# A change to a kernel

A Trainium2 kernel in raw Bass. Each change is traced through the code before it is run; then its result is given, and at the end why.

## The inputs

From the reference program:

~~~python
D_MODEL = 1024
BATCH = 1
SEQ = 256
DEPTH = 2
MLA_HEADS = 8
MLA_NOPE = 64
MLA_ROPE = 32
MLA_V = 64
MLA_Q_RANK = 768
MLA_KV_RANK = 256
DSA_HEADS = 4
DSA_DIM = 64
IDX_HEADS = 8
IDX_DIM = 32
DSA_TOPK_MAX = 256
RET_HEADS = 4
RET_DK = 64
RET_DV = 64
RET_CHUNK = 128
D_FF = 4 * D_MODEL
ROPE_THETA = 10000.0
EPS = 1e-6
Q_BLOCK = 128
MIX_WIDTH = MLA_HEADS * MLA_V + DSA_HEADS * DSA_DIM + RET_HEADS * RET_DV
MLA_COLS = (MLA_Q_RANK, MLA_KV_RANK, MLA_ROPE)
DSA_COLS = (DSA_HEADS * DSA_DIM, DSA_DIM, DSA_DIM, IDX_HEADS * IDX_DIM, IDX_DIM, IDX_HEADS)
RET_COLS = (RET_HEADS * RET_DK, RET_HEADS * RET_DK, RET_HEADS * RET_DV, RET_HEADS * RET_DV)
SPLITS = MLA_COLS + DSA_COLS + RET_COLS
IN_WIDTH = sum(SPLITS)
DEPTH_2 = 1
ATT_PATTERNS = ((128, 1), (512, 4), (2048, 16))
N_ATT_GROUPS = 3
HEADS_PER_GROUP = 4
ATT_HEADS = N_ATT_GROUPS * HEADS_PER_GROUP
HEAD_DIM = 64
ATT_WIDTH = ATT_HEADS * HEAD_DIM
ATT_OUT_WIDTH = HEADS_PER_GROUP * HEAD_DIM
RWKV_HEADS = 8
def setup_inputs(seed=0):
    out = dict(first_inputs(seed))
    for name, value in second_inputs(seed + 1).items():
        if name != "x":
            out[name + "_2"] = value
    return out
def setup_inputs(seed=0):
    import zlib
    import numpy as np
    out = dict(_drawn_inputs(seed))
    spreads = {}
    factors = {'q_norm_gain_2': 3.31,
     'k_norm_gain_2': 5.541,
     'rwkv_ln_b_2': 4.073,
     'b_group_router_2': 56.13,
     'b_expert_router_2': 3.072}
    for name, (base, spread) in spreads.items():
        noise = np.random.default_rng([zlib.crc32(name.encode()), seed]).standard_normal(out[name].shape)
        drawn = base * np.exp(spread * noise) if base else spread * noise
        out[name] = jnp.asarray(drawn.astype(out[name].dtype))
    for name, factor in factors.items():
        out[name] = (out[name] * factor).astype(out[name].dtype)
    return out
~~~

## The kernel

This version passes the check below. Parts that the changes do not touch are left out, as marked.

~~~python
from contextlib import ExitStack
import numpy as np
import concourse.bass as bass
import concourse.mybir as mybir
from concourse.alu_op_type import AluOpType as ALU
F32 = mybir.dt.float32
F32R = mybir.dt.float32r
ACT = mybir.ActivationFunctionType
AX = mybir.AxisListType
def col_blocks(width):
    return [(c, min(512, width - c)) for c in range(0, width, 512)]
P = 128
SEQ, D = 256, 1024
T = SEQ // P
KD = D // P
# ... lines 16 to 21 left out
DSA_H, DSA_E = 4, 64
# ... lines 23 to 34 left out
GRP, HPG, ATT_E = 3, 4, 64
ATT_H = GRP * HPG
ATT_W = ATT_H * ATT_E
PATTERNS = ((128, 1), (512, 4), (2048, 16))
BUCKETS, REL_MAX = 32, 2048
RW_H, RW_E = 8, 64
RW_W = RW_H * RW_E
LORA_W, LORA_A, LORA_G = 64, 64, 160
C_R, C_K, C_V, C_XW, C_XA, C_XG, RW_IN = np.cumsum([0, RW_W, RW_W, RW_W, LORA_W, LORA_A, LORA_G]).tolist()
GN_EPS = 64e-5
GATE_W = 2 * D
EG, EPG, D_EXP = 4, 8, 512
NE = EG * EPG
PAIRS = RW_H // 2
DECAY_RATE = -float(np.exp(-0.5))
RW_BLOCKS, QKV_BLOCKS, GATE_BLOCKS = col_blocks(RW_IN), col_blocks(3 * ATT_W), col_blocks(GATE_W)
# ... lines 51 to 67 left out
        for stage, i, bank, eng in plan:
# ... lines 69 to 74 left out
class UnitView:
    def __init__(self, units, eng, psum, turn=None):
# ... lines 77 to 99 left out
    def wait_full(self, key):
        if self.U.u[key][0] > self.seen["full"]:
            self.seen["full"] = self.U.u[key][0]
            self.e.wait_ge(self.U.full, self.full_count(key))
        return self.bank(key)
    def emptied_by(self, key, ins, eng):
        n, bank, want, idx, _ = self.U.u[key]
# ... lines 107 to 118 left out
        for key, bank, eng in plan:
# ... lines 120 to 123 left out
        for key, bank, eng in plan:
# ... lines 125 to 128 left out
class RoundView:
# ... lines 130 to 141 left out
    def wait_full(self, key, ago=0):
        self.e.wait_ge(self.U.full, self.full_at(key, ago))
        return self.bank(key)
    def emptied_by(self, key, ins):
        ins.then_inc(self.U.read[self.U.u[key][2]], 1)
    def wait_emptied(self, key, ago=0):
        _, _, eng, idx, _ = self.U.u[key]
# ... lines 149 to 151 left out
        self.sem, self.per_turn = sem, per_turn
# ... lines 153 to 167 left out
class SplitWeights:
# ... lines 169 to 196 left out
    def wait_split_free(self, view, j, turn):
        ago, i = self.held_before(j, self.splits)
        unit = self.pieces[i][2]
# ... lines 200 to 203 left out
        elif ago:
            view.e.wait_ge(self.U.full, turn * self.U.n + self.U.u[unit][0])
        else:
            view.wait_full(unit)
def interleave(stage, n, banks, engs):
    return [(stage, i, banks[i % len(banks)], engs[i % len(engs)]) for i in range(n)]
GROUPS = [(True, t, (h, h + 2)) for t in range(T) for h in range(2)] + \
         [(False, t, tuple(range(h, h + 4 // (t + 1)))) for t in range(T) for h in range(0, MLA_H, 4 // (t + 1))]
N_DSA = 4
NG = len(GROUPS)
IDX_UNITS = [(t, (h, h + 4)) for t in range(T) for h in range(IDX_H // 2)]
RET_UNITS = [(t, s, h) for t, s in ((0, 0), (1, 0), (1, 1)) for h in range(2)]
def layer_plan():
    proj = interleave("proj", len(IN_BLOCKS) * T, (4, 5, 6, 7), "A")
    idx_scores = interleave("idxS", len(IDX_UNITS), (0, 1, 2, 3), "A")
    scores, turned, values = ({g: (m, g, bank(g), e) for g in range(NG)} for m, e, bank in (
# ... lines 220 to 223 left out
    plan = interleave("tr1", 4, (0, 1, 2, 3), "V")
# ... lines 225 to 254 left out
        p += ff1(b) + (ff2(b - 1) if b else [])
    return p + ff2(FFB - 1)
ATT_UNITS = [(t, h) for t in range(T) for h in range(HPG)]
NA = len(ATT_UNITS)
# ... lines 259 to 264 stand in the diff
def second_plan():
    plan = interleave("tr1", 4, (0, 1, 2, 3), "V")
    plan += interleave("rw", PROJ_RW, (4, 5, 6, 7), "VA")
    plan += interleave("bias", 1, (0,), "V")
    qkv = [(*unit[:3], "A" if unit[1] < 2 * T else unit[3]) for unit in interleave("qkv", PROJ_QKV, (1, 2, 3, 0), "VA")]
# ... lines 270 to 286 stand in the diff
    for t in range(T):
        for i in range(len(LEVELS)):
            for par in range(2):
                plan += [("X", (2 * t + par) * 8 + i, 4 * par + 3, "V"), ("TT", (2 * t + par) * 8 + i, 4 * par + 2, "A")]
# ... lines 291 to 339 left out
    for name, _, _ in pieces:
# ... lines 341 to 360 left out
    plan = []
# ... lines 362 to 380 left out
    before, mid = (i[:, None] <= i[None, :]), (i < P // 2)[:, None]
# ... lines 382 to 423 left out
def program(nc, io, out):
    tables = shape_tables()
    with ExitStack() as ctx:
        def sb(name, words, rows=P):
            return ctx.enter_context(nc.sbuf_tensor(name, [rows, words], F32))
        def sem(name):
            return ctx.enter_context(nc.semaphore(name))
# ... lines 431 to 476 left out
        hTs = sb("hTs", KD * SEQ)
# ... lines 478 to 492 left out
        def area(o, n):
            return arena1[:, o:o + n]
# ... lines 495 to 528 left out
        rstd_x, rstd_ff = stat[:, 92:94], stat[:, 94:96]
        def area(o, n):
            return arena2[:, o:o + n]
        qkv = area(0, T * 3 * ATT_W).rearrange("p (t w) -> p t w", t=T)
        pf = area(4608, T * RW_IN).rearrange("p (t w) -> p t w", t=T)
        gates = area(8256, T * GATE_W).rearrange("p (t w) -> p t w", t=T)
# ... lines 535 to 538 left out
        bufA, bufB, bufK, bufR, rw_g = (wide(12352 + 1024 * j) for j in range(5))
        prev = area(12352, T * RW_IN).rearrange("p (t w) -> p t w", t=T)
        mu = area(16000, RW_IN)
        vec = {n: area(17472 + RW_W * j, RW_W) for j, n in enumerate(("w0", "a0", "k_k", "k_a", "r_k", "ln_w", "ln_b"))}
# ... lines 543 to 545 left out
        lora_w = area(22592, 3 * RW_W).rearrange("p (j w) -> p j w", j=3)
        bias_m = area(24128, ATT_H * SEQ).rearrange("p (h k) -> p h k", h=ATT_H)
        bias_row = area(24128, 384)
        bias_tab = area(24512, ATT_H)
# ... lines 550 to 556 stand in the diff
        rwT = [area(1024 * j, 1024).rearrange("p (c s) -> p c s", c=PAIRS) for j in range(4)]
        core = [{n: area(21056 + 3584 * par + 512 * j, PAIRS * w).rearrange("p (c s) -> p c s", c=PAIRS)
                 for j, (n, w) in enumerate((("NT", P), ("T", HALF), ("TT", HALF), ("X", HALF), ("Mak", P), ("Mrb", P), ("Mrk", P)))}
                for par in range(2)]
# ... lines 561 to 588 left out
        kk_n, bonus, rw_mean, rw_var = (stat2[:, 48 + 16 * j:64 + 16 * j] for j in range(4))
        head_rows = lambda a, t: a[:, t * RW_H:(t + 1) * RW_H]
        sdec = stat2[:, 112:116]
# ... lines 592 to 602 left out
        LW = SplitWeights(layer_pieces(), LU, raw_loaded, sem("weights_hi"), {"P": sem("weights_lo_pool"), "V": sem("weights_lo_dve")},
# ... lines 604 to 640 left out
        prev_zero = sem("prev_zero")
        prev_loaded = sem("prev_loaded")
        pm_ready = sem("pm_ready")
        lora_in = sem("lora_in")
# ... lines 645 to 651 stand in the diff
        qk_ready = sem("qk_ready")
        att_max = sem("att_max")
        att_exp = sem("att_exp")
        att_inverse, att_normed = sem("att_inverse"), sem("att_normed")
        cum_exp, sdec_ready = sem("cum_exp"), sem("sdec_ready")
        scaled = sem("scaled")
# ... lines 658 to 675 left out
        last_loaded = [[sem(f"last_loaded{i}_{q_}") for q_ in range(parts - 1)] for i, parts in enumerate(LAST_PARTS)]
# ... lines 677 to 691 left out
        def second_slot(name):
            _, k, w = second_weight(name)
# ... lines 694 to 700 left out
        def piece_words(W, j):
            _, k, w = layer_weight(W.pieces[j][0], 0) if W is LW else second_piece(W.pieces[j][0])
# ... lines 703 to 719 left out
        def _(sp):
            sp.dma_start(shared_c[:], io["shared_c"]).then_inc(shared_loaded, 16)
            for l in range(DEPTH):
                for j, (name, _, _) in enumerate(LW.pieces):
                    LW.wait_raw_free(sp, j, l)
                    src, k, w = layer_weight(name, l)
                    sp.dma_start(LW.raw(j, k * w), src).then_inc(raw_loaded[j % RAWS], 16)
# ... lines 727 to 731 left out
            for j, (name, _, _) in enumerate(PW.pieces):
# ... lines 733 to 735 left out
                src, k, w = second_piece(name)
                sp.dma_start(PW.raw(j, k * w), src).then_inc(raw2_loaded[j % RAWS2], 16)
# ... lines 738 to 765 left out
            for name, _ in SW.blocks:
                s = SW.where[name][0]
                src, k, w = second_weight(name)
# ... lines 769 to 778 left out
            for load in loads:
# ... lines 780 to 793 left out
                else:
                    dst, src, s = first_turn[load[0]]
# ... lines 796 to 849 left out
        def transposes(pe, units, stage, src, js=range(4)):
# ... lines 851 to 858 left out
        def row_transposes(pe, units, key, src):
            bank = units.begin(key)
            for k in range(src.shape[1] // P):
                ins = pe.transpose(bank[:, k * P:(k + 1) * P], src[:, k * P:(k + 1) * P], ident)
            units.finish(key, ins)
        def token_major(pe, units, key, lhs, w, ks=None):
# ... lines 865 to 872 left out
        def _(pe):
            def split_products(W, units, h, weight, turn):
# ... lines 875 to 878 left out
                def arrived(name):
                    j = W.index[name]
                    _, k, w = weight(name)
# ... lines 882 to 905 left out
            with pe.Fori(0, DEPTH) as l:
# ... lines 907 to 927 left out
                def index_scores(units_of):
                    for i in units_of:
                        t, heads = IDX_UNITS[i]
# ... lines 931 to 936 left out
                def masked_bank(g):
                    dsa, t, heads = GROUPS[g]
# ... lines 939 to 943 left out
                def add_scores(g, j, bank):
                    dsa, t, heads = GROUPS[g]
# ... lines 946 to 966 left out
                def attend_values(g):
                    dsa, t, heads = GROUPS[g]
# ... lines 969 to 977 left out
                def turn_mix(j):
                    bank = units.begin(("mixT", j))
                    src = (mix_mla, mix_rest)[j // 2]
# ... lines 981 to 1044 left out
                for i in range(0, len(RET_UNITS), 2):
                    t, s, _ = RET_UNITS[i]
# ... lines 1047 to 1093 left out
                units.wait_emptied(("O", 2), ("O", 3))
# ... lines 1095 to 1097 left out
                for g in range(N_DSA, NG + 2):
# ... lines 1099 to 1115 left out
                    if g == NG + 1:
                        units.wait_emptied(*(("O", N_DSA + u) for u in (0, 2, 3)))
# ... lines 1118 to 1120 left out
                units.wait_emptied(*(("O", g) for g in range(NG)))
# ... lines 1122 to 1172 left out
                ff2(FFB - 1)
            units = UnitView(SU, pe, psum)
            def weights(name):
                s, i = SW.where[name]
# ... lines 1177 to 1189 stand in the diff
                pe.matmul(bank[:, c:c + 1], bufR[:, 0, c * P:(c + 1) * P], second("halves")[:, 1:2], start=True, stop=False)
                ins = pe.matmul(bank[:, c:c + 1], bufR[:, 1, c * P:(c + 1) * P], second("halves")[:, 0:1], start=False, stop=True)
                if c == PAIRS - 1:
                    units.finish(("sdec", 0), ins)
            def cumulate(j):
                bank = units.begin(("cum", j))
                units.finish(("cum", j), pe.matmul(bank, second(CUMS[j]), bufR[:, j // 2, :], start=True, stop=True))
# ... lines 1197 to 1216 left out
            for t in range(T):
                c = slice(t * P, (t + 1) * P)
                for j, r in enumerate((slice(0, LORA_W), slice(LORA_W, P))):
                    bank = units.begin(("lora", 3 * t + j))
                    units.finish(("lora", 3 * t + j), pe.matmul(bank, loraT[r, 0, c], lora_w[r, 0, :], start=True, stop=True))
# ... lines 1222 to 1229 stand in the diff
                for c in range(2):
                    for t in range(T):
# ... lines 1232 to 1237 stand in the diff
                banks = [units.begin(("S", 2 * p + u)) for u in range(2)]
                for g in range(GRP):
                    for u in range(2):
                        c, r = (g * HPG + ATT_UNITS[2 * p][1]) // 2, slice(ATT_E * u, ATT_E * (u + 1))
                        ins = pe.matmul(banks[u][:, g * nk:(g + 1) * nk], qT[r, c, t * P:(t + 1) * P], kT[r, c, 0:nk], start=True, stop=True)
                        if g == GRP - 1:
                            units.finish(("S", 2 * p + u), ins)
            def turn_attended(i):
                pe.wait_ge(att_normed, i + 1)
                for n, (unit, h) in enumerate(TURNED):
                    if unit == i:
                        bank = units.begin(("PT", n))
                        for c in range(GRP):
                            ins = pe.transpose(bank[:, c * P:(c + 1) * P], att_s[i % 4][:, (GRP * h + c) * P:(GRP * h + c + 1) * P], ident)
                        units.finish(("PT", n), ins)
            def value_pair(p):
                t, h0 = ATT_UNITS[2 * p]
                units.wait_emptied(*(("PT", n) for n, (i, _) in enumerate(TURNED) if i // 2 == p))
                bank = units.begin(("O", p))
                for g in range(GRP):
                    for s in range(t + 1):
# ... lines 1259 to 1265 stand in the diff
                for j in js:
                    t, src = j // 4, (bufA, bufB, bufK, bufR)[j % 4]
                    pe.wait_ge(scaled, t + 1)
# ... lines 1269 to 1286 stand in the diff
                units.wait_emptied(("O", 2 * t), ("O", 2 * t + 1))
                token_major(pe, units, ("yatt", u), lambda k: attT[:, k, t * P:(t + 1) * P], w[:, :, c * 512:(c + 1) * 512])
            def core_inputs(t, name):
                tok = slice(t * P, (t + 1) * P)
# ... lines 1291 to 1301 left out
            def core_diagonals(t):
                A, B = rwT[0:2]
# ... lines 1304 to 1318 left out
            units.wait_emptied(*(("rwT", j) for j in range(8)))
# ... lines 1320 to 1322 left out
            for t in range(T):
# ... lines 1324 to 1332 left out
                for i in range(len(LEVELS)):
# ... lines 1334 to 1340 left out
                    for par in range(2):
                        n, m = 2 * t + par, core[par]
                        units.wait_emptied(("X", 8 * n + i), ("TT", 8 * n + i))
# ... lines 1344 to 1616 left out
        def high_transposed(act, units, stage, gain, h, ready, js=range(4)):
            for j in js:
                bank = units.wait_full((stage, j))
                for kk in range(2):
                    k, g = 2 * j + kk, gain(2 * j + kk)
                    src = bank[:, kk * SEQ:(kk + 1) * SEQ]
                    ins = act.activation(h[:, 0, k, :], src, ACT.Copy, **({} if g is None else {"scale": g}))
                ins.then_inc(ready.sem, 1)
        def low_transposed(dve, units, stage, nth, gain, h, ready, turn, js=range(4), before=0):
            for i, j in enumerate(js):
                bank = units.wait_full((stage, j))
                ready.wait(dve, 4 * nth + before + i + 1, turn)
                for kk in range(2):
                    k, g = 2 * j + kk, gain(2 * j + kk)
                    src, hi, lo = bank[:, kk * SEQ:(kk + 1) * SEQ], h[:, 0, k, :].bitcast(F32), h[:, 1, k, :]
# ... lines 1632 to 1647 left out
        def _(act):
# ... lines 1649 to 1651 left out
            with act.Fori(0, DEPTH) as l:
# ... lines 1653 to 1672 left out
                def rectify(units_of):
                    for i in units_of:
                        t, heads = IDX_UNITS[i]
# ... lines 1676 to 1701 left out
                for t in range(T):
                    bank = units.wait_full(("dsaT", t))
                    act.activation(dsaT[:, 0:2, t * P:(t + 1) * P], bank[:, 0:2 * P].rearrange("p (c s) -> p c s", c=2), ACT.Copy,
                                   scale=DSA_E ** -0.5)
# ... lines 1706 to 1724 left out
                for t in range(T):
                    bank = units.wait_full(("proj", 5 * T + t))
                    act.activation(proj[:, t, C_RV:C_RG], bank[:, 0:C_RG - C_RV], ACT.Copy, scale=rstd_x[:, t:t + 1])
                    units.emptied_by(("proj", 5 * T + t), act.activation(proj[:, t, C_RG:IN_W], bank[:, C_RG - C_RV:IN_W - C_RV], ACT.Silu,
                                                                                           scale=rstd_x[:, t:t + 1]), "A")
# ... lines 1730 to 1757 left out
                act.activation(ret_rstd, ret_var, ACT.Sqrt, bias=eps_c, scale=1.0 / RET_E).then_inc(ret_std_ready.sem, 1)
# ... lines 1759 to 1795 left out
            def empty(key, dst, n, func=ACT.Copy, **scale):
                bank = units.wait_full(key)
                units.emptied_by(key, act.activation(dst, bank[:, 0:n], func, **scale), "A")
# ... lines 1799 to 1818 left out
            def lora_rows():
                act.wait_ge(pm_ready, 1)
                act.activation(pf[:, :, C_XG:RW_IN], pf[:, :, C_XG:RW_IN], ACT.Sigmoid)
                act.activation(pf[:, :, C_XW:C_XA], pf[:, :, C_XW:C_XA], ACT.Tanh).then_inc(lora_in, 1)
# ... lines 1823 to 1833 left out
                if b == len(QKV_BLOCKS) - 3:
                    lora_rows()
            for t in range(T):
                empty(("lora", 3 * t + 2), rw_g[:, t, :], RW_W)
# ... lines 1838 to 1852 stand in the diff
                    bank = units.wait_full(("qkT", j)).rearrange("p (n s) -> p n s", s=P)
                    units.emptied_by(("qkT", j), act.activation(dst.rearrange("p (n s) -> p n s", s=P), bank[:, :, ::-1], ACT.Copy), "A")
                else:
                    empty(("qkT", j), dst, 512)
            def exponentiate(i):
                n = GRP * (ATT_UNITS[i][0] + 1) * P
                act.wait_ge(att_max, i + 1)
                act.activation(att_s[i % 4][:, 0:n], att_s[i % 4][:, 0:n], ACT.Exp, scale=-1.0,
                               bias=rowmax[:, i % 4:i % 4 + 1], accum_out=rowsum[:, i % 4:i % 4 + 1])
# ... lines 1862 to 1896 stand in the diff
                        key, m = ("TT", 8 * (2 * t + par) + i), core[par]
                        if i < len(LEVELS):
                            empty(key, m["TT"].rearrange("p c s -> p (c s)"), PAIRS * HALF)
                        else:
                            bank = units.wait_full(key)[:, 0:PAIRS * HALF].rearrange("p (c s) -> p c s", c=PAIRS)
# ... lines 1902 to 1905 left out
                    if t == 1 and i == 3:
                        act.wait_ge(gn_ss, 1)
                        act.activation(head_rows(rw_var, 0), head_rows(rw_var, 0), ACT.Sqrt, bias=gn_eps_c, scale=1.0 / RW_E).then_inc(gn_std, 1)
# ... lines 1909 to 1920 left out
            act.activation(head_rows(rw_var, 1), head_rows(rw_var, 1), ACT.Sqrt, bias=gn_eps_c, scale=1.0 / RW_E).then_inc(gn_std, 1)
# ... lines 1922 to 1928 left out
            act.activation(rows_high[:, 0, :], x[:, 0, :], ACT.Copy, scale=rstd[:, 0:1]).then_inc(xn2_ready, 1)
# ... lines 1930 to 1932 left out
            act.activation(rows_high[:, 1, :], x[:, 1, :], ACT.Copy, scale=rstd[:, 1:2]).then_inc(xn2_ready, 1)
            act.wait_ge(route_max, 1)
            act.activation(ra[0][:, 0:T * EG], ra[0][:, 0:T * EG], ACT.Exp).then_inc(route_exp, 1)
            act.wait_ge(pair_diff, 1)
            act.activation(ra[5][:, 0:T], ra[5][:, 0:T], ACT.Exp).then_inc(pair_exp, 1)
# ... lines 1938 to 1941 left out
            act.activation(takeT[:].rearrange("p (t n) -> p t n", t=T), ident.unsqueeze(1).to_broadcast([P, T, P]), ACT.Copy,
                           scale=0.0).then_inc(y_zero, 1)
            act.wait_ge(turns_ready, 1)
            act.sem_inc(EU.read["A"], EU.cnt["A"])
            def high_rows(units, h, ago):
                for c in range(2):
                    bank = units.wait_full(("y", h, c), ago)
                    act.activation(y_parts[:, 0, c * 512:(c + 1) * 512], bank, ACT.Copy, scale=gate_slot).then_inc(y_high, 1)
            act.wait_ge(first_given, 1)
            bodies = act.value_load(turns_i[0:1, 0:1], min_val=TURNS // 2, max_val=TURNS // 2 * PASSES)
            with act.Fori(0, bodies) as body:
                units = RoundView(EU, act, psum, body)
                for h in range(2):
                    bank = units.wait_full(("gate", h))
# ... lines 1956 to 1987 left out
        def _(pool):
            pool.sem_inc(LW.lo["P"], len(LW.lo_order["P"]))
            pool.sem_inc(pool_started, 1)
            pool.wait_ge(x_loaded, 16)
            pool.sem_inc(x_done.sem, 2 * T)
# ... lines 1993 to 2021 left out
                    pool.memset(prev[0:1, 0, :], 0.0).then_inc(prev_zero, 1)
            for i in range(NA):
                n = GRP * (ATT_UNITS[i][0] + 1) * P
# ... lines 2025 to 2030 stand in the diff
                               pf[:, :, C_V:C_XW].rearrange("p t (h e) -> p t h e", e=RW_E),
                               bonus.rearrange("p (t h) -> p t h", t=T).unsqueeze(3).to_broadcast([P, T, RW_H, RW_E]),
                               ALU.mult).then_inc(bonus_v, 1)
# ... lines 2034 to 2037 left out
            pool.tensor_tensor(minus_state, zeros.unsqueeze(1).to_broadcast([P, PAIRS, P]), state, ALU.subtract).then_inc(state_ready, 1)
            flat, heads, squares = bufA[:, 0, :], rw_o[:, 0:RW_H, :], rw_sq[:, 0:RW_H, :]
# ... lines 2040 to 2043 left out
            pool.tensor_tensor(squares, heads, heads, ALU.mult).then_inc(first_squares, 1)
# ... lines 2045 to 2050 left out
            pool.tensor_tensor(flat, flat, rw_g[:, 0, :], ALU.mult).then_inc(first_o_ready, 1)
        @block.vector
        def _(dve):
# ... lines 2054 to 2056 left out
            dve.sem_inc(LW.lo["V"], len(LW.lo_order["V"]))
# ... lines 2058 to 2061 left out
            dve.tensor_tensor(gains2[:, 2 * KD:3 * KD], gains2[:, 2 * KD:3 * KD], gains2[:, 0:KD], ALU.mult).then_inc(gain_product, 1)
            for l in range(DEPTH):
# ... lines 2064 to 2109 left out
                def negative_max(g):
                    dsa, t, heads = GROUPS[g]
                    nk, nh = (t + 1) * P, len(heads)
                    bank = units.wait_full(("S", g))[:, 0:nh * nk].rearrange("p (h k) -> p h k", h=nh)
# ... lines 2114 to 2116 left out
                    dve.tensor_scalar(m, m, -1.0, None, ALU.mult).then_inc(rowmax_ready.sem, 1)
# ... lines 2118 to 2122 left out
                def attend_out(g):
                    dsa, t, heads = GROUPS[g]
                    bank, nh = units.wait_full(("O", g)), len(heads)
                    step = heads[1] - heads[0]
                    dst = (mix_rest if dsa else mix_mla)[:, t, 0:512].rearrange("p (h e) -> p h e", e=MLA_V)
                    units.emptied_by(("O", g), dve.tensor_tensor(
                        dst[:, heads[0]:heads[0] + step * (nh - 1) + 1:step, :],
                        bank[:, 0:nh * MLA_V].rearrange("p (h e) -> p h e", h=nh),
                        rinv[g % 3][:, 0:nh].unsqueeze(2).to_broadcast([P, nh, MLA_V]), ALU.mult), "V")
# ... lines 2132 to 2276 left out
            def channels(name):
                return vec[name].unsqueeze(1).to_broadcast([P, T, RW_W])
# ... lines 2279 to 2293 left out
            dve.tensor_tensor(rstd_x, rstd_x, rstd[:, 0:T], mul).then_inc(rstd2_ready, 1)
# ... lines 2295 to 2301 left out
            dve.sem_inc(bias_done, 1)
# ... lines 2303 to 2319 left out
            dve.tensor_tensor(pf[:, 1, :], pf[:, 1, :], prev[:, 1, :], add).then_inc(pm_ready, 1)
            for b, (c, w) in list(enumerate(QKV_BLOCKS))[2:]:
                bank = units.wait_full(("qkv", T * b))
                units.emptied_by(("qkv", T * b), dve.tensor_scalar(qkv[:, 0, c:c + w], bank[:, 0:w], rstd_x[:, 0:1], None, mul), "V")
            dve.wait_ge(vec_loaded, 16 * len(vec))
# ... lines 2325 to 2330 left out
            dve.sem_inc(wa_in, 1)
            r_, k_, v_ = (pf[:, :, c:c + RW_W] for c in (C_R, C_K, C_V))
            heads = lambda a: a.rearrange("p t (h e) -> p t h e", e=RW_E)
            hshape = [P, T, RW_H, RW_E]
            th = lambda a: a.rearrange("p (t h) -> p t h", t=T)
# ... lines 2336 to 2339 left out
            dve.tensor_reduce(th(kk_n), heads(bufK), AX.X, add).then_inc(kk_ss, 1)
            units.wait_emptied(*(("qkv", j) for j in range(PROJ_QKV)))
# ... lines 2342 to 2371 left out
            for t in range(T):
                dve.scalar_tensor_tensor(bufK[:, t, :], bufB[:, t, :], -1.0, vec["k_a"], add, mul)
            dve.drain()
            for t in range(T):
# ... lines 2376 to 2388 stand in the diff
                bank = units.bank(("cum", j))
                if CUMS[j] == "cum_excl":
                    units.emptied_by(("cum", j), dve.tensor_tensor(bufA[:, t, :], bank, bufA[:, t, :], mul), "V")
                else:
                    units.emptied_by(("cum", j), dve.tensor_tensor(bufR[:, t, :], bank, r_[:, t, :], mul), "V")
                    dve.tensor_tensor(bufB[:, t, :], bufB[:, t, :], bufK[:, t, :], mul)
                    dve.drain()
                    dve.tensor_tensor(bufK[:, t, :], bufK[:, t, :], k_[:, t, :], mul)
                    dve.drain()
                    dve.sem_inc(scaled, 1)
            def add_bias(i):
                t, hg = ATT_UNITS[i]
                nk = (t + 1) * P
                if i >= 4:
                    units.wait_full(("PT", max(n for n, (unit, _) in enumerate(TURNED) if unit == i - 4)))
                by_group = lambda a: a[:, 0:GRP * nk].rearrange("p (g k) -> p g k", g=GRP)
                bank = units.wait_full(("S", i))
                units.emptied_by(("S", i), dve.tensor_tensor_reduce(
                    by_group(att_s[i % 4]), by_group(bank), bias_m[:, hg:hg + (GRP - 1) * HPG + 1:HPG, SEQ - nk:SEQ],
                    -1.0, -TAKEN, add, ALU.min, rowmax[:, i % 4:i % 4 + 1]), "V")
                dve.drain()
                dve.sem_inc(att_max, 1)
            def invert_sums(i):
                dve.wait_ge(att_exp, i + 1)
                dve.reciprocal(rinv[0][:, i % 4:i % 4 + 1], rowsum[:, i % 4:i % 4 + 1]).then_inc(att_inverse, 1)
            def empty_values(p):
                t, k = ATT_UNITS[2 * p][0], ATT_UNITS[2 * p][1] // 2
                bank = units.wait_full(("O", p))
                units.emptied_by(("O", p), dve.tensor_copy(attT[:, k, t * P:(t + 1) * P], bank[:, 0:P][:, ::-1]), "V")
            def empty_turned_rw(j):
# ... lines 2419 to 2439 stand in the diff
                g = gates[:, t, c * 512:(c + 1) * 512]
                units.emptied_by(("yatt", u), dve.tensor_tensor(g, bank, g, mul), "V")
            def head_norm(t, step):
# ... lines 2443 to 2454 left out
                elif step == 2:
                    dve.tensor_reduce(var, sq, AX.X, add).then_inc(gn_ss, 1)
# ... lines 2457 to 2476 left out
            def first_variances():
                dve.wait_ge(first_squares, 1)
                dve.tensor_reduce(head_rows(rw_var, 0), rw_sq[:, 0:RW_H, :], AX.X, add).then_inc(gn_ss, 1)
# ... lines 2480 to 2485 stand in the diff
                dve.tensor_tensor(a, a, g, add).then_inc(mixed, 1)
            every = lambda table: table.unsqueeze(1).to_broadcast([P, PAIRS, table.shape[1]])
            over_pairs = lambda bank, w: bank[:, 0:PAIRS * w].rearrange("p (c s) -> p c s", c=PAIRS)
# ... lines 2489 to 2492 left out
                    units.emptied_by((name, 2 * t + par), dve.tensor_tensor(core[par][name], bank, every(mask), mul), "V")
# ... lines 2494 to 2498 left out
                for par in range(2):
                    dve.tensor_tensor(core[par]["T"], core[par]["T"], every(second("minus_level1")[:, HALF:P]), add).then_inc(core_start, 1)
                masked_inputs(t, "NT")
# ... lines 2502 to 2507 stand in the diff
                    for par in range(2):
                        key = ("X", 8 * (2 * t + par) + i)
                        bank = over_pairs(units.wait_full(key), HALF)
                        units.emptied_by(key, dve.tensor_tensor(core[par]["X"], bank, every(level), mul), "V")
                    for par in range(2):
                        key, a = ("T", 8 * (2 * t + par) + i), core[par]["T"]
                        units.emptied_by(key, dve.tensor_tensor(a, over_pairs(units.wait_full(key), HALF), a, add), "V")
# ... lines 2515 to 2539 left out
                    units.emptied_by(key, dve.tensor_copy(bufA[:, t, 4 * RW_E * i:4 * RW_E * (i + 1)], bank), "V")
                if t == 0:
                    bank = units.wait_full(("state", 0)).rearrange("p (c e) -> p c e", c=PAIRS)
                    dve.wait_ge(sdec_ready, 1)
# ... lines 2544 to 2550 left out
                    dve.sem_inc(state_made, 1)
# ... lines 2552 to 2556 left out
            dve.sem_inc(o_ready, 1)
# ... lines 2558 to 2562 left out
            def turned(u):
# ... lines 2564 to 2567 left out
            def inverse_root(t):
# ... lines 2569 to 2571 left out
                dve.sem_inc(rstd2_ready, 1)
# ... lines 2573 to 2676 left out
            dve.sem_inc(EU.read["V"], EU.cnt["V"] - len(GATHER_BANKS))
# ... lines 2678 to 2771 left out
~~~

## The check

Each version is built for the chip and then run in the instruction-level simulator with its race detector on. The run must end, and the outputs must be finite and agree with the reference within bounds. A version can fail by a data race, a semaphore race, a deadlock, NaN or inf, wrong values, a read of memory that it has not written, or a refusal by the build. The simulator fills memory that was never written with NaN and refuses most reads of bytes that still belong to an earlier tile.

## Change 1, to the kernel above

~~~diff
--- before.py
+++ after.py
@@ -259,6 +259,7 @@
 CUMS = ("cum_excl", "cum_incl") * T
 ATT_PAIRS = NA // 2
 TURNED = [(i, h) for i, (t, _) in enumerate(ATT_UNITS) for h in range(t + 1)]
+TURNED_AT = (4, 5, 3, 5, 3, 5, 0, 1, 4, 5, 0, 1)
 SDEC_AT = {(1, 1): 0, (2, 1): 1, (3, 0): 2, (3, 2): 3}
 CORE = [(t, par) for t in range(T) for par in range(2)]
 PROJ_RW, PROJ_QKV, PROJ_GATE = (T * len(b) for b in (RW_BLOCKS, QKV_BLOCKS, GATE_BLOCKS))
@@ -270,17 +271,13 @@
     plan += qkv[:-T] + interleave("loraT", T, (4, 5), "A") + qkv[-T:]
     plan += interleave("lora", 3 * T, (6, 7, 4, 5, 6, 7), "VVA")
     gate = interleave("gate", PROJ_GATE, (0, 1, 2, 3), "A")
-    plan += gate[:-T] + interleave("sdec", 1, (4,), "A") + gate[-T:]
-    plan += interleave("qkT", 6, (4, 5, 6, 7), "A")
-    scored = [("S", i, ((0, 2, 1, 3)[i] if t == 0 else ((0, 1), (2, 3))[i % 2]), "V") for i, (t, _) in enumerate(ATT_UNITS)]
-    turned = [("PT", n, (4, 5)[n % 2], "A") for n in range(len(TURNED))]
-    rwT = interleave("rwT", 8, (0, 1, 2, 3, 6, 4, 5, 1), "AV")
-    plan += scored[0:4] + [("cum", 0, 6, "V")]
-    for p in range(ATT_PAIRS):
-        plan += [unit for unit, (i, _) in zip(turned, TURNED) if i // 2 == p] + scored[2 * p + 4:2 * p + 6]
-        plan += [("cum", p + 1, 6, "V")] if p + 1 < ATT_PAIRS else rwT[:4]
-        plan += [("O", p, 7, "V")]
-    plan += rwT[4:]
+    scored = [("S", i, ((0, 6, 1, 7)[i] if t == 0 else ((0, 1), (6, 7))[i % 2]), "V") for i, (t, _) in enumerate(ATT_UNITS)]
+    turned = {i: [("PT", n, TURNED_AT[n], "A") for n, (unit, _) in enumerate(TURNED) if unit == i] for i in range(NA)}
+    cum, values = [("cum", j, (0, 4, 2, 4)[j], "V") for j in range(2 * T)], [("O", p, (3, 1, 1, 1)[p], "V") for p in range(ATT_PAIRS)]
+    rwT = interleave("rwT", 8, (2, 6, 7, 3, 0, 7, 2, 4), "AV")
+    plan += gate[:-T] + interleave("qkT", 6, (5, 6, 7, 0, 1, 5), "A") + scored[0:4] + interleave("sdec", 1, (4,), "A") + scored[4:6]
+    plan += turned[0] + gate[-T:] + cum[0:1] + turned[1] + cum[1:3] + turned[2] + scored[6:8] + turned[3] + values[0:1] + cum[3:4] + values[1:2]
+    plan += turned[4] + rwT[0:1] + turned[5] + rwT[1:4] + values[2:3] + rwT[4:5] + turned[6] + rwT[5:6] + turned[7] + rwT[6:8] + values[3:4]
     pair = lambda t, name, bank, eng, i=None: [(name, 2 * t + par if i is None else (2 * t + par) * 8 + i, 4 * par + bank, eng) for par in range(2)]
     starts = lambda t: pair(t, "N", 1, "V") + pair(t, "NT", 0, "V")
     plan += [("yatt", 0, 7, "V")] + starts(0) + [("yatt", 1, 7, "V")]
@@ -550,7 +547,8 @@
         qk_gain = area(24600, 2 * GRP * ATT_E).rearrange("p (j g e) -> p j g e", j=2, g=GRP)
         att_s = [area(27200 + 768 * b, 768) for b in range(4)]
         qk_sq = area(27200, T * ATT_W).rearrange("p (t w) -> p t w", t=T)
-        att_p = [area(30272, 768), area(18496, 768)]
+        att_p = [area(o, GRP * P) for o in (30272, 18496, 30656, 18880)] + [area(30272, 768), area(18496, 768)] + att_s[0:2]
+        bonus_rows = hTs[:, 1024:2048].rearrange("p (t w) -> p t w", t=T)
         loraT = area(28736, 3 * SEQ).rearrange("p (j s) -> p j s", j=3)
         attT = hTs[:, 512:1024].rearrange("p (k s) -> p k s", k=2)
         oT = [area(o, 512).rearrange("p (k s) -> p k s", k=4) for o in (28736, 17472)]
@@ -645,7 +643,7 @@
         wa_in = sem("wa_in")
         wa_ready = sem("wa_ready")
         kk_ss, kk_std = sem("kk_ss"), sem("kk_std")
-        preproc_done = sem("preproc_done")
+        bonus_product, late_gates = sem("bonus_product"), sem("late_gates")
         bonus_ready, bonus_v = sem("bonus_ready"), sem("bonus_v")
         bias_done, bias_stored, bias_loaded = sem("bias_done"), sem("bias_stored"), sem("bias_loaded")
         qk_ss_ready, qk_std = sem("qk_ss_ready"), sem("qk_std")
@@ -1177,13 +1175,15 @@
                 pe.wait_ge(slot_loaded[s], 16 * i)
                 return second_slot(name)
             _, _, _, part2 = split_products(PW, units, hTp2, second_piece, 0)
+            def project_piece(stage, b, i, w):
+                part2(stage, (stage, b, i), [(T * b, slice(0, w))], 2 * i, i == 0, i == 3)
+                if stage == "gate" and (b, i) in SDEC_AT:
+                    sum_decays(SDEC_AT[b, i])
             def project(stage, blocks, which=slice(None)):
                 for b, (_, w) in list(enumerate(blocks))[which]:
                     for i in range(4):
                         units.wait_emptied(("tr1", i))
-                        part2(stage, (stage, b, i), [(T * b, slice(0, w))], 2 * i, i == 0, i == 3)
-                        if stage == "gate" and (b, i) in SDEC_AT:
-                            sum_decays(SDEC_AT[b, i])
+                        project_piece(stage, b, i, w)
             def sum_decays(c):
                 pe.wait_ge(wa_ready, 1)
                 bank = units.bank(("sdec", 0)) if c else units.begin(("sdec", 0))
@@ -1222,8 +1222,9 @@
                 bank, rest = units.begin(("lora", 3 * t + 2)), slice(0, LORA_G - P)
                 pe.matmul(bank, loraT[:, 1, c], lora_w[:, 1, :], start=True, stop=False)
                 units.finish(("lora", 3 * t + 2), pe.matmul(bank, loraT[rest, 2, c], lora_w[rest, 2, :], start=False, stop=True))
-            project("gate", GATE_BLOCKS)
-            pe.wait_ge(bias_loaded, 16)
+            project("gate", GATE_BLOCKS, slice(0, -1))
+            last_gate = lambda i: project_piece("gate", len(GATE_BLOCKS) - 1, i, GATE_BLOCKS[-1][1])
+            last_gate(0)
             pe.wait_ge(qk_ready, 1)
             for j in range(6):
                 bank = units.begin(("qkT", j))
@@ -1232,6 +1233,7 @@
                         col = j // 3 * ATT_W + (2 * (j % 3) + c) * P
                         ins = pe.transpose(bank[:, c * SEQ + t * P:c * SEQ + (t + 1) * P], qkv[:, t, col:col + P], ident)
                 units.finish(("qkT", j), ins)
+            last_gate(1)
             units.wait_emptied(*(("qkT", j) for j in range(6)))
             def score_pair(p):
                 t, nk = ATT_UNITS[2 * p][0], (ATT_UNITS[2 * p][0] + 1) * P
@@ -1259,7 +1261,7 @@
                         c = g * (t + 1) + s
                         for u in range(2):
                             v = 2 * ATT_W + (g * HPG + h0 + u) * ATT_E
-                            ins = pe.matmul(bank[ATT_E * u:ATT_E * (u + 1), 0:P], qkv[:, s, v:v + ATT_E], att_p[u][:, c * P:(c + 1) * P],
+                            ins = pe.matmul(bank[ATT_E * u:ATT_E * (u + 1), 0:P], qkv[:, s, v:v + ATT_E], att_p[2 * p + u][:, c * P:(c + 1) * P],
                                             start=(c == 0), stop=(c == GRP * (t + 1) - 1))
                 units.finish(("O", p), ins)
             def turn_rw(js):
@@ -1269,18 +1271,31 @@
                     row_transposes(pe, units, ("rwT", j), src[:, t, :])
             score_pair(0)
             score_pair(1)
+            last_gate(2)
+            score_pair(2)
+            turn_attended(0)
+            last_gate(3)
             cumulate(0)
-            for p in range(ATT_PAIRS):
-                turn_attended(2 * p)
-                turn_attended(2 * p + 1)
-                if p + 2 < ATT_PAIRS:
-                    score_pair(p + 2)
-                if p + 1 < ATT_PAIRS:
-                    cumulate(p + 1)
-                else:
-                    turn_rw(range(4))
-                value_pair(p)
-            turn_rw(range(4, 8))
+            turn_attended(1)
+            cumulate(1)
+            cumulate(2)
+            turn_attended(2)
+            score_pair(3)
+            turn_attended(3)
+            value_pair(0)
+            cumulate(3)
+            value_pair(1)
+            turn_attended(4)
+            turn_rw((0,))
+            turn_attended(5)
+            turn_rw((1, 2, 3))
+            value_pair(2)
+            turn_rw((4,))
+            turn_attended(6)
+            turn_rw((5,))
+            turn_attended(7)
+            turn_rw((6, 7))
+            value_pair(3)
             w = weights(("att_out", 0))
             def project_att(u):
                 t, c = u // 2, u % 2
@@ -1838,15 +1853,15 @@
             act.wait_ge(wa_in, 1)
             act.activation(bufB, bufB, ACT.Sigmoid)
             act.activation(bufR, bufR, ACT.Sigmoid).then_inc(wa_ready, 1)
-            for b, (c, w) in enumerate(GATE_BLOCKS):
-                if b == len(GATE_BLOCKS) - 1:
-                    empty(("sdec", 0), sdec, PAIRS)
+            for b, (c, w) in enumerate(GATE_BLOCKS[:-1]):
                 while_projecting("gate", b, lambda: [empty(("gate", T * b + t), gates[:, t, c:c + w], w, ACT.Sigmoid, scale=rstd_x[:, t:t + 1]) for t in range(T)])
                 if b == 0:
                     act.wait_ge(kk_ss, 1)
                     act.activation(kk_n, kk_n, ACT.Sqrt).then_inc(kk_std, 1)
                     act.wait_ge(qk_ss_ready, 1)
                     act.activation(stat2[:, 0:48], stat2[:, 0:48], ACT.Sqrt, bias=eps_c, scale=1.0 / ATT_E).then_inc(qk_std, 1)
+            last_c, last_w = GATE_BLOCKS[-1]
+            last_gates = gates[:, :, last_c:last_c + last_w]
             for j in range(6):
                 dst = (qT, kT)[j // 3][:, 2 * (j % 3):2 * (j % 3) + 2, :].rearrange("p c s -> p (c s)")
                 if j < 3:
@@ -1862,35 +1877,50 @@
                 act.drain()
                 act.sem_inc(att_exp, 1)
             def empty_attended(i):
-                if i >= 2:
-                    units.wait_full(("O", i // 2 - 1))
+                if i in (4, 5):
+                    units.wait_full(("O", 1))
                 for n, (unit, h) in enumerate(TURNED):
                     if unit == i:
-                        empty(("PT", n), att_p[i % 2][:, GRP * h * P:GRP * (h + 1) * P], GRP * P)
+                        empty(("PT", n), att_p[i][:, GRP * h * P:GRP * (h + 1) * P], GRP * P)
             def exponentiate_sums(j):
                 bank = units.wait_full(("cum", j))
                 if CUMS[j] == "cum_incl":
                     act.activation(bufK[:, j // 2, :], bank, ACT.Exp, scale=-1.0)
                     act.drain()
                 act.activation(bank, bank, ACT.Exp).then_inc(cum_exp, 1)
-            exponentiate(0)
-            exponentiate(1)
-            exponentiate_sums(0)
-            for p in range(ATT_PAIRS):
-                for i in (2 * p, 2 * p + 1):
-                    if i + 2 < NA:
-                        exponentiate(i + 2)
-                    empty_attended(i)
-                if p == 0:
-                    act.activation(sdec, sdec, ACT.Exp).then_inc(sdec_ready, 1)
-                if p + 1 < ATT_PAIRS:
-                    exponentiate_sums(p + 1)
             def empty_rw(j):
                 bank = units.wait_full(("rwT", j))
                 units.emptied_by(("rwT", j), act.activation(rwT[j % 4][:, :, j // 4 * P:(j // 4 + 1) * P],
                                                             bank.rearrange("p (c s) -> p c s", c=PAIRS), ACT.Copy), "A")
-            for j in (0, 2, 4, 6):
-                empty_rw(j)
+            exponentiate(0)
+            exponentiate(1)
+            exponentiate(2)
+            empty(("sdec", 0), sdec, PAIRS)
+            exponentiate(3)
+            empty_attended(0)
+            exponentiate(4)
+            for t in range(T):
+                empty(("gate", PROJ_GATE - T + t), last_gates[:, t, :], last_w, scale=rstd_x[:, t:t + 1])
+            exponentiate_sums(0)
+            empty_attended(1)
+            act.activation(sdec, sdec, ACT.Exp).then_inc(sdec_ready, 1)
+            exponentiate_sums(1)
+            empty_attended(2)
+            exponentiate(5)
+            exponentiate_sums(2)
+            empty_attended(3)
+            exponentiate(6)
+            exponentiate_sums(3)
+            empty_attended(4)
+            empty_attended(5)
+            exponentiate(7)
+            empty_rw(0)
+            empty_rw(2)
+            empty_rw(4)
+            empty_attended(6)
+            empty_attended(7)
+            empty_rw(6)
+            act.activation(last_gates, last_gates, ACT.Sigmoid).then_inc(late_gates, 1)
             for t in range(T):
                 for i in range(len(LEVELS) + 1):
                     for par in range(2):
@@ -2025,6 +2055,10 @@
                 pool.wait_ge(att_inverse, i + 1)
                 pool.tensor_tensor(att_s[i % 4][:, 0:n], att_s[i % 4][:, 0:n], rinv[0][:, i % 4:i % 4 + 1].to_broadcast([P, n]),
                                    ALU.mult).then_inc(att_normed, 1)
+            r_, k_ = pf[:, :, C_R:C_R + RW_W], pf[:, :, C_K:C_K + RW_W]
+            pool.tensor_tensor(bonus_rows, r_, k_, ALU.mult)
+            pool.drain()
+            pool.tensor_tensor(bonus_rows, bonus_rows, vec["r_k"].unsqueeze(1).to_broadcast([P, T, RW_W]), ALU.mult).then_inc(bonus_product, 1)
             pool.wait_ge(bonus_ready, 1)
             pool.wait_ge(scaled, T)
             pool.tensor_tensor(pf[:, :, C_R:C_K].rearrange("p t (h e) -> p t h e", e=RW_E),
@@ -2376,13 +2410,6 @@
                 dve.scalar_tensor_tensor(k_[:, t, :], bufK[:, t, :], 1.0, k_[:, t, :], add, mul)
             dve.tensor_tensor(bufB, bufB, bufA, mul)
             dve.drain()
-            dve.tensor_tensor(bufK, r_, k_, mul)
-            dve.drain()
-            dve.tensor_tensor(bufK, bufK, channels("r_k"), mul)
-            dve.drain()
-            dve.tensor_reduce(th(bonus), heads(bufK), AX.X, add).then_inc(bonus_ready, 1)
-            dve.drain()
-            dve.sem_inc(preproc_done, 1)
             def scale_rw(j):
                 t = j // 2
                 dve.wait_ge(cum_exp, j + 1)
@@ -2419,21 +2446,30 @@
                 bank = units.wait_full(("rwT", j)).rearrange("p (c s) -> p c s", c=PAIRS)
                 units.emptied_by(("rwT", j), dve.tensor_copy(rwT[j % 4][:, :, j // 4 * P:(j // 4 + 1) * P], bank), "V")
             dve.wait_ge(bias_loaded, 16)
-            add_bias(0)
-            add_bias(1)
-            for p in range(ATT_PAIRS):
-                for i in (2 * p, 2 * p + 1):
-                    if i + 2 < NA:
-                        add_bias(i + 2)
-                    invert_sums(i)
-                scale_rw(p)
-                if p:
-                    empty_values(p - 1)
-            for j in (1, 3):
+            for i in range(4):
+                add_bias(i)
+            invert_sums(0)
+            invert_sums(1)
+            add_bias(4)
+            invert_sums(2)
+            add_bias(5)
+            invert_sums(3)
+            invert_sums(4)
+            scale_rw(0)
+            scale_rw(1)
+            add_bias(6)
+            empty_values(0)
+            invert_sums(5)
+            scale_rw(2)
+            invert_sums(6)
+            empty_values(1)
+            add_bias(7)
+            scale_rw(3)
+            invert_sums(7)
+            empty_values(2)
+            for j in (1, 3, 5, 7):
                 empty_turned_rw(j)
-            empty_values(ATT_PAIRS - 1)
-            for j in (5, 7):
-                empty_turned_rw(j)
+            empty_values(3)
             def gate_att(u):
                 t, c = u // 2, u % 2
                 bank = units.wait_full(("yatt", u))
@@ -2480,6 +2516,8 @@
             def gate_rw(u):
                 t, c = u // 2, u % 2
                 bank = units.wait_full(("yrw", u))
+                if c:
+                    dve.wait_ge(late_gates, 1)
                 g, a = gates[:, t, D + c * 512:D + (c + 1) * 512], gates[:, t, c * 512:(c + 1) * 512]
                 units.emptied_by(("yrw", u), dve.tensor_tensor(g, bank, g, mul), "V")
                 dve.drain()
@@ -2502,6 +2540,8 @@
             gate_att(0)
             start_inverse(0)
             gate_att(1)
+            dve.wait_ge(bonus_product, 1)
+            dve.tensor_reduce(th(bonus), heads(bonus_rows), AX.X, add).then_inc(bonus_ready, 1)
             for t in range(T):
                 for i in range(len(LEVELS)):
                     level = second("levels")[:, i * HALF:(i + 1) * HALF]
~~~

### Trace

Step 1. The diff in order.
- Plan constants: adds `TURNED_AT`.
- `second_plan`: new banks and order for S, PT, cum, O, rwT and qkT, and a new order for sdec and the last two gate units.
- Arena: `att_p` becomes eight views (words 30272, 18496, 30656, 18880, then two of 768 words, then `att_s[0:2]`). `bonus_rows` is placed in `hTs[:, 1024:2048]`.
- Semaphores: `preproc_done` goes; `bonus_product` and `late_gates` come.
- PE: the last gate block is split into four pieces among qkT and scores; `att_p[2*p+u]`; a hand-written order of scores, turns, cums, rwT transposes and values.
- ACT: the last gates are emptied linearly and the Sigmoid comes later; new order of exponentials and empties.
- Pool: the r·k·r_k product goes into `bonus_rows`.
- DVE: that product is removed, a new order of `add_bias`, `scale_rw` and empties, a `late_gates` wait in `gate_rw`, and the bonus reduction after `gate_att(1)`.

Step 2. `TURNED` length. Units 0..3 have t=0, so one PT each; units 4..7 have two each: 4 + 8 = 12. `TURNED_AT` has 12 entries, so the indices fit.

Step 3. sdec. `SDEC_AT` closes at `(3, 2): 3`, the third piece of the last gate block, which is `last_gate(2)`, after `score_pair(1)`. The plan puts sdec after `scored[0:4]`. The finish order agrees. Its bank 4 is not used by S or qkT (5, 6, 7, 0, 1, 5). The last gates are units 6 and 7 on banks 2 and 3, also free of those.

Step 4. New `att_p` views. Units 0..3 need 384 words: 30272..30656, 18496..18880, 30656..31040, 18880..19264. Units 4 and 5 reuse these ranges. `if i in (4, 5): units.wait_full(("O", 1))` orders that after `value_pair(1)`, the last reader. `k_a` at 19008 is overlapped, but DVE reads it before the `add_bias` calls that lead to any PT. `r_k` starts at 19520, past 19264, so Pool's later read is not touched. Units 6 and 7 write `att_s[0]` and `att_s[1]`, which PE read for PT of units 4 and 5, earlier in PE order than PT of 6 and 7. The ranges hold.

Step 5. Bonus product. Pool writes `bonus_rows` after its loop over `NA`, drains, multiplies and increments `bonus_product`. DVE waits for 1 before reducing, and increments `bonus_ready`, which Pool awaits. `r_` and `k_` were finished by DVE ahead of the `att_inverse` increments that Pool has waited for. The previous users of `hTs[1024:2048]` are in left-out lines; nothing is concluded there. All operands are in SBUF, so Pool may take them.

Step 6. Late gates. ACT writes them linearly, applies Sigmoid in place at the end of the sequence, and increments `late_gates`. `gate_rw` reads `D + c * 512`; with c=1 this is the last block, and `if c:` waits. The other block was given its Sigmoid in the first loop.

Step 7. Where do the rwT results land, and is anything there still being read? `qkv = area(0, T * 3 * ATT_W)`: row t starts at 2304·t, and v starts 1536 later. `rwT = [area(1024 * j, 1024)...]` lies on top of it. With `j // 4 * P`, rwT unit j<4 fills words 1024·(j%4) + 256·c + 0..127, and j≥4 fills +128..255.

For unit j=2, the words are 2048..2175, 2304..2431, 2560.. and 2816... `value_pair(2)` is t=1, h0=0. Its lines read `v = 2 * ATT_W + (g * HPG + h0 + u) * ATT_E`. For g=2, s=0: u=0 gives 1536 + 8·64 = 2048, and u=1 gives 2112. So PE reads exactly 2048..2175, the same words as rwT unit 2, c=0.

Step 8. Before the change, PE ran `turn_rw(range(4))` at p=3, after `value_pair(2)`. A full rwT 2 therefore implied that heads 0 and 1 were finished. The remaining `value_pair(3)` reads heads 2 and 3 (1664..1791, 1920..2047, 2176..2303 for s=0), disjoint from units 0..3. Units 4..7 followed `value_pair(3)`. That ordering was what made the overlay legal.

Step 9. Now PE runs `turn_rw((1, 2, 3))` and then `value_pair(2)`, and the plan agrees: `rwT[1:4] + values[2:3]`. ACT runs `empty_attended(5)`, `exponentiate(7)`, `empty_rw(0)`, `empty_rw(2)`. What does `empty_rw(2)` wait for? `units.wait_full(("rwT", 2))`, a completion before O 2. `exponentiate(7)` waits for `att_max` 8 from `add_bias(7)`, which DVE issues before `empty_values(2)` and which needs only S 7 and PT of unit 3. `empty_attended` waits on O 1 at most. None of these implies that O 2 is full. So ACT's write of 2048..2175 and PE's matmul read of `qkv[:, 0, 2048:2176]` are unordered.

Step 10. Could PE be held so that its reads are always first? `value_pair(2)` waits for PT of units 4 and 5 to be emptied, which ACT does shortly before `empty_rw(0)` and `empty_rw(2)`. That places both at about the same time and orders neither. Matmuls in program order on PE say nothing about ACT. DVE's rwT 1 and 3 are safe here, since `empty_values(2)` precedes them with its O 2 wait.

Step 11. The same fault recurs with pair 3. PE does `turn_rw((5,))` and `turn_rw((6, 7))` before `value_pair(3)`. Unit 6 fills 2176..2303, heads 2 and 3 of g=2; ACT's `empty_rw(6)` waits only for rwT 6. Unit 5 fills 1664..1791 and 1920..2047, and DVE empties 5 and 7 before `empty_values(3)`. Three more unordered write-after-read pairs.

Step 12. Empty counts. DVE empties in the order S 6, O 0, cum 2, O 1, S 7, cum 3, while the plan has cum 2, S 6, S 7, O 0, cum 3, O 1. ACT empties PT of unit 5 before rwT 0, the reverse of the plan. Whether a plan index counts in that order lies in left-out lines, so no verdict rests on it.

Step 13. Deadlock. `value_pair(0)` needs PT 0 and 1 emptied, which ACT reaches after cum 0. `cumulate(3)` and `scale_rw(3)` follow `exponentiate_sums(3)`, which needs only `cumulate(3)`. `add_bias(7)` needs PT of unit 3, turned before `value_pair(0)`. No cycle appears in the printed waits.

Step 14. Weighing. The unordered overlay of rwT 2 on v words 2048..2175 is present on every schedule as a missing order. The pair 3 overlaps come later. Wrong values could follow from it, but the race detector should meet the unordered accesses first. The forecast is a data race in SBUF between an ACT or DVE rwT copy and a PE value matmul.

Verdict before the run: it fails with a data race (chance of passing: 5 in 100).

### Result

The version was refused by the build.

~~~text
AssertionError: (('PT', 6), 'A', 'A', 38, {'A': 37, 'V': 0})
  line 1915, in _: empty_attended(5)
  line 1884, in empty_attended: empty(("PT", n), att_p[i][:, GRP * h * P:GRP * (h + 1) * P], GRP * P)
  line 1813, in empty: units.emptied_by(key, act.activation(dst, bank[:, 0:n], func, **scale), "A")
  line 108, in emptied_by: assert want == eng and idx == self.emptied[eng], (key, want, eng, idx, self.emptied)
~~~

## Trying a fix

Step 12 holds: the plan gives rwT 0 A's index 37 and PT 6, unit 5's first, index 38; ACT's count is 37. Its DVE mismatch would follow. A repair supplies plan order on both engines, plus O 2 and O 3 waits for steps 9 and 11.

~~~diff
--- before.py
+++ after.py
@@ -1890,4 +1890,6 @@
                 act.activation(bank, bank, ACT.Exp).then_inc(cum_exp, 1)
             def empty_rw(j):
+                if j % 4:
+                    units.wait_full(("O", 2 + j // 4))
                 bank = units.wait_full(("rwT", j))
                 units.emptied_by(("rwT", j), act.activation(rwT[j % 4][:, :, j // 4 * P:(j // 4 + 1) * P],
@@ -1913,7 +1915,7 @@
             exponentiate_sums(3)
             empty_attended(4)
+            empty_rw(0)
             empty_attended(5)
             exponentiate(7)
-            empty_rw(0)
             empty_rw(2)
             empty_rw(4)
@@ -2444,4 +2446,5 @@
                 units.emptied_by(("O", p), dve.tensor_copy(attT[:, k, t * P:(t + 1) * P], bank[:, 0:P][:, ::-1]), "V")
             def empty_turned_rw(j):
+                units.wait_full(("O", 2 + j // 4))
                 bank = units.wait_full(("rwT", j)).rearrange("p (c s) -> p c s", c=PAIRS)
                 units.emptied_by(("rwT", j), dve.tensor_copy(rwT[j % 4][:, :, j // 4 * P:(j // 4 + 1) * P], bank), "V")
@@ -2458,15 +2461,17 @@
             scale_rw(0)
             scale_rw(1)
+            scale_rw(2)
             add_bias(6)
+            add_bias(7)
             empty_values(0)
             invert_sums(5)
-            scale_rw(2)
             invert_sums(6)
+            scale_rw(3)
             empty_values(1)
-            add_bias(7)
-            scale_rw(3)
             invert_sums(7)
+            for j in (1, 3):
+                empty_turned_rw(j)
             empty_values(2)
-            for j in (1, 3, 5, 7):
+            for j in (5, 7):
                 empty_turned_rw(j)
             empty_values(3)
~~~

ACT now empties PT 4, 5, rwT 0, PT 6, 7, and DVE empties cum 2, S 6, S 7, O 0, cum 3, O 1, rwT 1, 3, O 2, both as planned. The new O waits order every rwT copy over v words after its matmul reads; neither product needs those copies first, so no cycle is seen. The risk is in left-out lines: earlier users of `hTs[:, 1024:2048]`, slot loads and the counts around the core. Chance of passing: 77 in 100.

The patched version passed the check.

The run confirms that the patched order passes the check; the patched version was not run on a chip. The patch cures the refusal. Neither the O waits nor the DVE order was tested alone. "neither product needs those copies first" is false: PE turns rwT 5 before O 3, and bank 7 needs rwT 2 emptied; rwT 2 waits only for O 2.

## Why change 1 failed

The deciding rule comes from the assert in the message: each engine must release its units in plan order. Before the change, `rwT[:4]` followed every PT unit in the plan, and ACT's loop over `empty_rw` followed every `empty_attended`, so the two agreed. DVE broke the same rule with cum 2 and S 6, and again by emptying O 2 before rwT 1 and 3; no refusal of DVE's order was run, since ACT's came first.

On a chip. The build refuses this version, so no program exists and nothing reaches a chip.

The trace in hindsight. Step 12 named the deciding pair, then let "no verdict" rest on it. It treated the index's meaning as unknown. The printed `n, bank, want, idx, _ = self.U.u[key]` inside `emptied_by(self, key, ins, eng)` shows each unit carrying a planned engine and an index, which pointed to a plan-order count. The assert itself stands in the left-out lines and is shown only by the message.

Step 14 ranked a race first, although a refusal at build time comes before any simulated race. The overlay in steps 7 to 11 is supported by the printed words and order, but was not run. The patched version orders it: rwT 1, 2 and 3 are copied only after O 2 is full, and rwT 5, 6 and 7 only after O 3 is full.

Step 13 says `cumulate(3)` follows `exponentiate_sums(3)`; the latter waits for cum 3, so the order is the reverse.

To carry over. When a change reorders a hand-written plan and the engine programs that follow it, list each engine's releases in plan order beside its program order, and treat any swap as a refusal candidate where each unit carries a planned engine and index.
